# A change to a kernel

A Trainium2 kernel in Tile for eight cores. Each change is traced through the code before it is run; then its result is given, and at the end why.

## The inputs

From the reference program:

~~~python
D_MODEL = 1024
BATCH = 1
SEQ = 256
DEPTH = 1
ATTN_HEADS = 8
HEAD_DIM = 64
ATTN_WIDTH = ATTN_HEADS * HEAD_DIM
CONV_GROUPS = 8
CONV_CH = D_MODEL - ATTN_WIDTH
MIX_WIDTH = ATTN_WIDTH + CONV_CH
IN_COLS = 3 * ATTN_WIDTH + 2 * CONV_CH
CONV_KERNEL = 31
MOBA_BLOCK = 256
MOBA_TOPK = 3
Q_CHUNK = 128
NUM_BUCKETS = 32
MAX_DISTANCE = 128
D_FF = -(-8 * D_MODEL // (3 * 256)) * 256
RMS_EPS = 1e-6
LN_EPS = 1e-5
NEG_INF = -1e30
ATTN_SCALE = HEAD_DIM ** -0.5
kernel_name = 'hymba_moba_conformer_block'
_drawn_inputs = setup_float32
def setup_float32(seed: int = 0) -> dict:
    key = jax.random.key(0)
    ks = jax.random.split(key, 16)
    f32 = jnp.float32
    nrm = lambda k, shape, scale: jax.random.normal(k, shape, f32) * scale
    return {
        'x': jax.random.normal(ks[0], (BATCH, SEQ, D_MODEL), f32),
        'mix_norm_g': 1.0 + nrm(ks[1], (DEPTH, D_MODEL), 0.02),
        'w_in': nrm(ks[2], (DEPTH, D_MODEL, IN_COLS), D_MODEL ** -0.5),
        'rel_bias': nrm(ks[3], (NUM_BUCKETS, ATTN_HEADS), 0.5),
        'conv_w': nrm(ks[4], (DEPTH, CONV_KERNEL, CONV_CH), CONV_KERNEL ** -0.5),
        'conv_b': nrm(ks[5], (DEPTH, CONV_CH), 0.02),
        'conv_ln_g': 1.0 + nrm(ks[6], (DEPTH, CONV_CH), 0.02),
        'conv_ln_b': nrm(ks[7], (DEPTH, CONV_CH), 0.02),
        'w_out': nrm(ks[8], (DEPTH, MIX_WIDTH, D_MODEL), MIX_WIDTH ** -0.5),
        'ffn_norm_g': 1.0 + nrm(ks[9], (DEPTH, D_MODEL), 0.02),
        'w_gate': nrm(ks[10], (DEPTH, D_MODEL, D_FF), D_MODEL ** -0.5),
        'w_up': nrm(ks[11], (DEPTH, D_MODEL, D_FF), D_MODEL ** -0.5),
        'w_down': nrm(ks[12], (DEPTH, D_FF, D_MODEL), D_FF ** -0.5),
        'final_norm_g': 1.0 + nrm(ks[13], (D_MODEL,), 0.02),
    }
def setup_float32(seed=0):
    import zlib
    import numpy as np
    out = dict(_drawn_inputs(seed))
    spreads = {}
    factors = {'mix_norm_g': 4.926,
     'conv_b': 9.284,
     'conv_ln_g': 16.941,
     'conv_ln_b': 17.611,
     'ffn_norm_g': 4.177,
     'final_norm_g': 7.515}
    for name, (base, spread) in spreads.items():
        noise = np.random.default_rng([zlib.crc32(name.encode()), seed]).standard_normal(out[name].shape)
        drawn = base * np.exp(spread * noise) if base else spread * noise
        out[name] = __import__('jax').numpy.asarray(drawn.astype(out[name].dtype))
    for name, factor in factors.items():
        out[name] = (out[name] * factor).astype(out[name].dtype)
    return out
def setup_inputs():
    return {k: jnp.asarray(v).astype(jnp.bfloat16) for k, v in setup_float32(0).items()}
~~~

## The kernel

This version passes the check below.

~~~python
import contextlib
import math
import ml_dtypes
import numpy as np
import concourse.bass as bass
from concourse import mybir
from concourse.kernels.custom_comms.operand import DstId, remote_transfer
from concourse.libnrt import PhysicalAddress, get_dma_mask_from_physical, logical_to_physical_core_id
BF = mybir.dt.bfloat16
F32 = mybir.dt.float32
ACT = mybir.ActivationFunctionType
OP = mybir.AluOpType
AX = mybir.AxisListType
AXES = ("core_a", "core_b", "hbm")
ALL = [list(range(8))]
NEG = -1e30
def input_shard_spec():
    return {
        "rel_bias": (None, AXES),
        "conv_w": (None, None, AXES),
        "conv_b": (None, AXES),
        "conv_ln_g": (None, AXES),
        "conv_ln_b": (None, AXES),
        "w_out": (None, None, AXES),
        "ffn_norm_g": (None, AXES),
        "w_gate": (None, None, AXES),
        "w_up": (None, None, AXES),
        "w_down": (None, AXES, None),
    }
def _bucket(d):
    if d < 16:
        return d
    v = 16 + int(np.float32(np.log(np.float32(d) / np.float32(16))) / np.float32(math.log(8.0)) * np.float32(16))
    return min(v, 31)
def _consts():
    p = np.arange(128)
    a = np.zeros((128, 144), np.float32)
    a[p, 127 - p] = 1.0
    a[p, 128 + p % 16] = 1.0
    oh = np.zeros((32, 256), np.float32)
    for j in range(256):
        oh[_bucket(255 - j), j] = 1.0
    return [t.astype(ml_dtypes.bfloat16) for t in (a, oh)]
def kernel(tc, ins, outs):
    nc = tc.nc
    out = outs[0]
    pid_act = nc.scalar.partition_id()
    ca_np, oh_np = _consts()
    ca_d = nc.inline_tensor(ca_np, name="const_a")
    oh_d = nc.inline_tensor(oh_np, name="const_oh")
    def after(inst, *events):
        for e in events:
            tc.add_manual_dep(inst.ins, e.ins.name,
                              mybir.DependencyInfo(mybir.DependencyClass.Sync, mybir.DependencyReason.DATA),
                              reason="load pacing")
    with tc.sbuf_pool(name="sb", bufs=1) as sb, tc.psum_pool(name="pp", bufs=7) as pp, \
            tc.psum_pool(name="pd", bufs=1) as pdm, \
            nc.allow_non_contiguous_dma(reason="small vectors and head slices"):
        def T(name, shape, dt=F32):
            return sb.tile(shape, dt, name=name)
        def P(name, dt=F32):
            return pp.tile([128, 512 if dt == F32 else 1024], dt, name=name, tag="ps")
        coll_tiles, hg_all = {}, []
        halves = [slice(0, 64), slice(64, 128)]
        hg_parts = [halves, [slice(0, 128)]]
        for i in range(2):
            coll_tiles["st%d" % i] = T("st_all%d" % i, [128, 8, 6])
            for b in range(2):
                coll_tiles["mx%d%d" % (i, b)] = T("mx_all%d%d" % (i, b), [128, 8, 64], BF)
            hg_all.append(T("hg_all%d" % i, [128, 8, 128], BF))
            for b, c in enumerate(hg_parts[i]):
                coll_tiles["hg%d%d" % (i, b)] = hg_all[i][:, :, c]
            coll_tiles["ss%d" % i] = T("ss_all%d" % i, [128, 8, 1])
            coll_tiles["o%d" % i] = T("o_all%d" % i, [128, 1024], BF)
        coll_tiles["hr"] = T("hr_all", [128, 8, 32], BF)
        pieces = [[512, 512], [640, 384]]
        for i in range(2):
            for c, w in enumerate(pieces[i]):
                coll_tiles["pd%d%d" % (i, c)] = T("pd_all%d%d" % (i, c), [128, w], BF)
        names = [n for n in coll_tiles if n not in ("hr", "pd01")]
        with tc.manual_schedule(), contextlib.ExitStack() as stack:
            nc.scalar.preload_act_table(ACT.Exp)
            xt = T("xt", [128, 2, 1024], BF)
            g1row = T("g1row", [8, 128], BF)
            nc.sync.dma_start(out=xt[:, 0, 0:512], in_=ins["x"][0, 0:128, 0:512])
            nc.gpsimd.dma_start(out=g1row[:], in_=ins["mix_norm_g"][0].rearrange("(k p) -> k p", p=128))
            nc.sync.dma_start(out=xt[:, 0, 512:1024], in_=ins["x"][0, 0:128, 512:1024])
            nc.sync.dma_start(out=xt[:, 1], in_=ins["x"][0, 128:256, :])
            pid = nc.sync.partition_id()
            wtmp = T("wtmp", [32, 64], BF)
            rel = T("rel", [32, 1], BF)
            oh = T("oh", [32, 256], BF)
            vrow = T("vrow", [128, 320], BF)
            w_ag = T("w_ag", [128, 2, 8, 64], BF)
            w_qk = T("w_qk", [128, 8, 2, 64], BF)
            w_v = T("w_v", [128, 8, 64], BF)
            wv5 = ins["w_in"][0].rearrange("(k p) (g h c) -> p k g h c", p=128, g=5, h=8)
            def wslice(g, pid=pid):
                return wv5[:, :, g, bass.ds(pid, 1), :].rearrange("p k h c -> p k (h c)")
            identp = T("identp", [128, 384], BF)
            nc.vector.memset(identp[:], 0.0)
            dmy = T("dmy", [128, 512], BF)
            nc.vector.memset(dmy[:], 0.0)
            nc.vector.memset(vrow[:], 0.0)
            for i in range(2):
                nc.vector.memset(coll_tiles["o%d" % i][:], 0.0)
            dps = pdm.tile([128, 512], F32, name="dps")
            def warm(n, cols=512):
                for _ in range(n):
                    nc.tensor.matmul(dps[:, 0:cols], lhsT=dmy[:, 0:128], rhs=dmy[:, 0:cols], start=True, stop=True)
            nc.gpsimd.dma_start(out=wtmp[0:31], in_=ins["conv_w"][0])
            ident = identp[:, 128:256]
            nc.gpsimd.affine_select(out=ident, in_=ident, compare_op=OP.not_equal, fill=1.0,
                                    base=0, pattern=[[-1, 128]], channel_multiplier=1)
            anti = T("anti", [32, 32], BF)
            nc.gpsimd.memset(anti[:], 0.0)
            nc.gpsimd.affine_select(out=anti[:], in_=anti[:], compare_op=OP.not_equal, fill=1.0,
                                    base=-30, pattern=[[1, 32]], channel_multiplier=1)
            nc.gpsimd.dma_start(out=vrow[0:1, 0:64], in_=ins["conv_b"][0:1, :])
            mhalf = T("mhalf", [128, 1])
            nc.gpsimd.memset(mhalf[:], -0.5)
            cc = stack.enter_context(tc.collective(
                replica_groups=ALL, shared_outs=[t[:] for t in coll_tiles.values()], sems=len(names)))
            sem = dict(zip(names, cc.sems))
            sem["hr"], sem["pd01"] = sem["ss1"], sem["pd00"]
            nc.scalar.dma_start(out=w_ag[:, 1], in_=wslice(4, pid_act))
            nc.scalar.dma_start(out=w_ag[:, 0], in_=wslice(3, pid_act))
            nc.sync.dma_start(out=rel[:], in_=ins["rel_bias"][:, :])
            nc.sync.dma_start(out=oh[:], in_=oh_d[:, :])
            nc.sync.dma_start(out=w_qk[:, :, 0], in_=wslice(0))
            nc.sync.dma_start(out=w_qk[:, :, 1], in_=wslice(1))
            nc.sync.dma_start(out=w_v[:], in_=wslice(2))
            cst = T("cst", [128, 144], BF)
            nc.sync.dma_start(out=cst[:], in_=ca_d[:, :])
            wo = T("wo", [128, 8, 128], BF)
            def load_wo(b):
                return nc.sync.dma_start(out=wo[64 * b:64 * b + 64], in_=ins["w_out"][0, 512 * b:512 * b + 512, :].rearrange(
                    "(r p) n -> p r n", p=64))
            xres = T("xres", [128, 2, 128], BF)
            nc.sync.dma_start(out=xres[:], in_=ins["x"][0].rearrange("(i p) (s n) -> p i s n", p=128, s=8)[
                :, :, bass.ds(pid, 1), :].rearrange("p i s n -> p i (s n)"))
            nc.sync.dma_start(out=vrow[0:1, 64:128], in_=ins["conv_ln_g"][0:1, :])
            cb, e16 = cst[:, 0:128], cst[:, 128:144]
            U = T("U", [128, 288], BF)
            nc.vector.memset(U[:, 0:32], 0.0)
            ones_c = T("ones_c", [128, 1], BF)
            nc.vector.memset(ones_c[:], 1.0)
            rows = T("rows", [128, 2, 128], BF)
            nc.vector.memset(rows[:], 0.0)
            ones_r, half_r = rows[:, 0], rows[:, 1]
            nc.vector.memset(rows[0:1, 0], 1.0)
            nc.vector.memset(rows[0:1, 1], -0.5)
            qk = [T("qk%d" % i, [128, 192], BF) for i in range(2)]
            uu = [T("u%d" % i, [128, 192], BF) for i in range(2)]
            for i in range(2):
                nc.vector.memset(qk[i][:, 128:192], 0.0)
                nc.vector.memset(uu[i][:], 0.0)
            eps = T("eps", [128, 1])
            nc.vector.memset(eps[:], 1e-6)
            erow = T("erow", [1, 384], BF)
            nc.vector.memset(erow[:, 256:384], NEG)
            i2 = T("i2", [128, 64], BF)
            for a in range(2):
                nc.vector.tensor_copy(i2[64 * a:64 * a + 64, :], ident[64 * a:64 * a + 64, 64 * a:64 * a + 64])
            ident_h = T("ident_h", [128, 128], BF)
            nc.vector.tensor_scalar(ident_h[:], ident, 0.5, None, OP.mult)
            warm(3)
            g1 = T("g1", [128, 8])
            ssx = T("ssx", [128, 4])
            junk = T("junk", [128, 1024], BF)
            xT = T("xT", [128, 8, 256], BF)
            r = T("r", [128, 2])
            re = T("re", [128, 2])
            wdiag = T("wdiag", [128, 16, 64], BF)
            wt = T("wt", [128, 16], BF)
            def diag(eng, lo, hi):
                eng.tensor_tensor(
                    wdiag[:, lo:hi, :],
                    i2[:].unsqueeze(1).to_broadcast([128, hi - lo, 64]),
                    wt[:, lo:hi].unsqueeze(2).to_broadcast([128, hi - lo, 64]),
                    OP.mult,
                )
            def xpose(i, lo, n):
                ps = P("ps_xT", BF)
                for k in range(n):
                    nc.tensor.transpose(ps[:, 128 * k:128 * k + 128], xt[:, i, 128 * (lo + k):128 * (lo + k) + 128], ident)
                return ps
            def evict(i, lo, n, ps):
                nc.vector.tensor_tensor(
                    xT[:, lo:lo + n, 128 * i:128 * i + 128],
                    ps[:, 0:128 * n].rearrange("p (k t) -> p k t", k=n),
                    g1[:, lo:lo + n].unsqueeze(2).to_broadcast([128, n, 128]),
                    OP.mult,
                )
            def square(i, h):
                nc.scalar.activation(junk[:, 512 * h:512 * h + 512], xt[:, i, 512 * h:512 * h + 512], ACT.Square,
                                     scale=1.0 / 16, accum_out=ssx[:, 2 * i + h:2 * i + h + 1])
            def rstd1(i):
                nc.gpsimd.tensor_scalar(re[:, i:i + 1], ssx[:, 2 * i:2 * i + 1], ssx[:, 2 * i + 1:2 * i + 2], 4e-6,
                                        OP.add, OP.add)
                nc.gpsimd.tensor_tensor(r[:, i:i + 1], re[:, i:i + 1], mhalf[:], OP.pow)
            square(0, 0)
            square(0, 1)
            warm(1, 384)
            x0a = xpose(0, 0, 4)
            ps = P("ps_g1", BF)
            nc.tensor.transpose(ps[:, 0:8], g1row[:], ident[0:8, 0:8])
            nc.vector.tensor_copy(g1[:], ps[:, 0:8])
            x0b = xpose(0, 4, 2)
            x0c = xpose(0, 6, 2)
            evict(0, 0, 4, x0a)
            evict(0, 4, 2, x0b)
            ps_w = P("ps_wt")
            for a in range(2):
                nc.tensor.matmul(ps_w[64 * a:64 * a + 64, 0:16], lhsT=wtmp[0:31, :],
                                 rhs=anti[0:31].rearrange("j (s h) -> j h s", h=2)[:, a], start=True, stop=True)
            for k in range(2):
                nc.scalar.activation(xT[:, 6 + k, 0:128], x0c[:, 128 * k:128 * k + 128], ACT.Copy, scale=g1[:, 6 + k:7 + k])
            nc.scalar.copy(wt[:], ps_w[:, 0:16])
            x1a = xpose(1, 0, 4)
            x1b = xpose(1, 4, 2)
            rstd1(0)
            diag(nc.gpsimd, 0, 5)
            diag(nc.gpsimd, 5, 11)
            nc.gpsimd.dma_start(out=vrow[0:1, 128:192], in_=ins["conv_ln_b"][0:1, :])
            bones = T("bones", [128, 128], BF)
            sel = T("sel", [128, 8, 128], BF)
            diag(nc.vector, 11, 16)
            def gather(name, src, **pat):
                cc.remote_dma_broadcast_einops(coll_tiles[name][:], src, remote_sem=sem[name], **pat)
            def to_rank0(sends):
                for arm in tc.SwitchCoreId([mybir.EngineType.Pool], n=256):
                    rank = arm.logical % 8
                    dst = logical_to_physical_core_id(arm.logical - rank, arm.node_id_4 & 1, trn_type="TRN2")
                    pa = PhysicalAddress.from_phys(dst)
                    mask = get_dma_mask_from_physical(arm.pa.phys, dst)
                    free = [e for e in range(16) if mask >> e & 1]
                    per = len(free) // 8
                    for name, src in sends:
                        cc.remote_dma_fused([
                            remote_transfer(
                                dst_ids=[DstId(rid=pa.rid, pnc=pa.pnc)],
                                dma_engine_mask=sum(1 << e for e in free[per * j:per * j + per]),
                                remote_sem=sem[name].sem,
                                src=src[16 * j:16 * j + 16, :],
                                dst=coll_tiles[name][16 * rank:16 * rank + 16, 128 * j:128 * j + 128],
                            ) for j in range(8)])
                    if rank == 0:
                        total = 0
                        for q in range(8):
                            sp = logical_to_physical_core_id(arm.logical + q, arm.node_id_4 & 1, trn_type="TRN2")
                            total += bin(get_dma_mask_from_physical(sp, dst)).count("1") // 8 * 8
                        for name, src in sends:
                            cc.wait_inc(sem[name], total, acquire=[coll_tiles[name][:]])
            def arrive(name):
                cc.wait_inc(sem[name], 16, acquire=[coll_tiles[name][:]])
                return coll_tiles[name]
            def glu_mm(i, g):
                ps = P("ps_glu")
                for k in range(8):
                    nc.tensor.matmul(ps[:, 0:64], lhsT=xT[:, k, 128 * i:128 * i + 128], rhs=w_ag[:, g, k],
                                     start=(k == 0), stop=(k == 7))
                return ps
            ident_r = [T("ident_r%d" % i, [128, 256], BF) for i in range(2)]
            def glu_t(i, pg):
                th = T("th%d" % i, [128, 64])
                nc.scalar.activation(th[:], pg[:, 0:64], ACT.Tanh, scale=r[:, i:i + 1])
                return th
            def scale_ident(i):
                nc.vector.tensor_scalar(ident_r[i][:], identp[:, 127:383], r[:, i:i + 1], None, OP.mult)
            def glu_u(i, th, pa):
                nc.vector.scalar_tensor_tensor(uu[i][:, 64:128], th[:], 1.0, pa[:, 0:64], OP.add, OP.mult)
            def u_transpose(i):
                ps = P("ps_uT")
                nc.tensor.matmul(ps[:, 0:128], lhsT=uu[i][:, 64:192], rhs=ident_r[i][:, 1:129], start=True, stop=False)
                nc.tensor.matmul(ps[:, 0:128], lhsT=uu[i][:, 0:128], rhs=ident_r[i][:, 0:128], start=False, stop=(i == 0))
                if i == 1:
                    nc.tensor.matmul(ps[:, 0:128], lhsT=uu[0][:, 0:128], rhs=ident_r[0][:, 128:256], start=False, stop=True)
                return ps
            def u_evict(i, ps):
                nc.vector.tensor_copy(U[:, 32 + 128 * i:160 + 128 * i], ps[:, 0:128])
            ps_y, ygh, st_ev = [], [], []
            def conv(i, mid=None):
                ps = P("ps_y")
                nc.tensor.matmul(ps[:, 0:64], lhsT=ones_r, rhs=vrow[:, 0:64], start=True, stop=False)
                for s in range(16):
                    if s == 6 and mid is not None:
                        mid()
                    lo = 32 + 128 * i - 2 * s
                    nc.tensor.matmul(ps[:, 0:64], lhsT=U[:, lo:lo + 128], rhs=wdiag[:, s], start=False, stop=(s == 15))
                ps_y.append(ps)
                st_in = T("st_in%d" % i, [128, 6])
                st_ev.append(nc.vector.bn_stats(st_in[:], ps[:, 0:64]))
                gather("st%d" % i, st_in[:], repeat="R p f -> S p R f")
            v = T("v", [128, 2, 64], BF)
            qkT = T("qkT", [128, 2, 256], BF)
            qT, kT = qkT[:, 0], qkT[:, 1]
            def qk_half(i, a, ps):
                for k in range(8):
                    nc.tensor.matmul(ps[:, 64 * a:64 * a + 64], lhsT=xT[:, k, 128 * i:128 * i + 128],
                                     rhs=w_qk[:, k, a], start=(k == 0), stop=(k == 7))
            def qk_mm(i):
                ps = P("ps_qk")
                for a in range(2):
                    qk_half(i, a, ps)
                return ps
            def v_mm(i):
                ps = P("ps_v")
                for k in range(8):
                    nc.tensor.matmul(ps[:, 0:64], lhsT=xT[:, k, 128 * i:128 * i + 128], rhs=w_v[:, k],
                                     start=(k == 0), stop=(k == 7))
                return ps
            def v_evict(i, ps):
                nc.scalar.activation(v[:, i], ps[:, 0:64], ACT.Copy, scale=r[:, i:i + 1])
            def q_transpose(i, ps):
                nc.tensor.matmul(ps, lhsT=qk[i][:, 0:128], rhs=ident_h[:], start=True, stop=True)
            def k_transpose(i, ps):
                nc.tensor.matmul(ps, lhsT=qk[i][:, 64:192], rhs=ident, start=True, stop=True)
            def qk_evict(i, ps):
                if i == 0:
                    nc.vector.tensor_scalar(qk[i][:, 0:128], ps[:, 0:128], r[:, i:i + 1], None, OP.mult)
                else:
                    nc.scalar.activation(qk[i][:, 0:128], ps[:, 0:128], ACT.Copy, scale=r[:, i:i + 1])
            pr = [T("pr%d" % i, [128, 256], BF) for i in range(2)]
            sm = [T("sm%d" % i, [128, 2]) for i in range(2)]
            mix = [T("mix%d" % i, [128, 128], BF) for i in range(2)]
            nmax = [T("nmax%d" % i, [128, 1]) for i in range(2)]
            pT = [T("pT%d" % i, [128, 256], BF) for i in range(2)]
            mx_in = [[T("mx_in%d%d" % (i, b), [128, 64], BF) for b in range(2)] for i in range(2)]
            bias = T("bias", [128, 256], BF)
            def score(i):
                nk = 128 * (i + 1)
                ps = P("ps_s")
                mm = [(cb, bias[:, 256 - nk:256]), (qT[:, 128 * i:128 * i + 128], kT[:, 0:nk])]
                for n, (a, b) in enumerate(mm[::-1] if i == 0 else mm):
                    nc.tensor.matmul(ps[:, 0:nk], lhsT=a, rhs=b, start=(n == 0), stop=(n == 1))
                return ps
            def soften(i, ps):
                nk = 128 * (i + 1)
                nc.vector.tensor_reduce(nmax[i][:], ps[:, 0:nk], AX.X, OP.max, negate=True)
                nc.scalar.activation(pr[i][:, 0:nk], ps[:, 0:nk], ACT.Exp, bias=nmax[i][:],
                                     accum_out=sm[i][:, 0:1])
            def scale_p(i):
                nc.vector.reciprocal(sm[i][:, 1:2], sm[i][:, 0:1])
            def attend(i):
                ps = P("ps_pT")
                for j in range(i + 1):
                    nc.tensor.matmul(ps[:, 128 * j:128 * j + 128], lhsT=pr[i][:, 128 * j:128 * j + 128], rhs=ident,
                                     start=True, stop=True)
                nc.scalar.activation(pT[i][:, 0:128 * (i + 1)], ps[:, 0:128 * (i + 1)], ACT.Copy, scale=2.0)
            def collect(i):
                ps = P("ps_o")
                for j in range(i + 1):
                    nc.tensor.matmul(ps[:, 0:64], lhsT=pT[i][:, 128 * j:128 * j + 128], rhs=v[:, j],
                                     start=(j == 0), stop=(j == i))
                nc.scalar.activation(mix[i][:, 0:64], ps[:, 0:64], ACT.Copy, scale=sm[i][:, 1:2])
            def mix_out(i):
                pss = []
                for c in halves:
                    ps = P("ps_mix")
                    nc.tensor.matmul(ps[:, c], lhsT=mix[i][:], rhs=ident[:, c], start=True, stop=True)
                    pss.append(ps)
                for b, c in enumerate(halves):
                    ev = nc.vector.tensor_copy(mx_in[i][b][:], pss[b][:, c])
                    gather("mx%d%d" % (i, b), mx_in[i][b][:], repeat="R p f -> S p R f")
                mx_ev.append(ev)
            mv = [T("mv%d" % i, [128, 2]) for i in range(2)]
            rs = [T("rs%d" % i, [128, 2]) for i in range(2)]
            zz = [T("zz%d" % i, [128, 64]) for i in range(2)]
            tz = [T("tz%d" % i, [128, 64]) for i in range(2)]
            mx_ev = []
            def ln_y(i):
                y = T("ygh%d" % i, [128, 64])
                nc.vector.tensor_tensor(y[:], ps_y[i][:, 0:64], gh, OP.mult)
                ygh.append(y)
            def ln_mv(i):
                st = arrive("st%d" % i)
                nc.vector.bn_aggr(mv[i][:], st[:])
            def ln_root(i):
                nc.vector.tensor_scalar(rs[i][:, 0:1], mv[i][:, 1:2], 1e-5, None, OP.add)
                nc.gpsimd.tensor_tensor(rs[i][:, 1:2], rs[i][:, 0:1], mhalf[:], OP.pow)
            def ln_za(i):
                nc.vector.scalar_tensor_tensor(zz[i][:], gh, mv[i][:, 0:1], ygh[i][:], OP.mult, OP.subtract)
            def ln_zb(i):
                nc.vector.scalar_tensor_tensor(zz[i][:], zz[i][:], rs[i][:, 1:2], bh, OP.mult, OP.subtract)
            def ln_su(i):
                nc.vector.scalar_tensor_tensor(mix[i][:, 64:128], tz[i][:], 1.0, zz[i][:], OP.add, OP.mult)
            r2 = T("r2", [128, 2])
            hg_ev = []
            hb = T("hb", [128, 8, 32], BF)
            def out_proj(i, mid=None):
                pss = []
                hg_in = T("hg_in%d" % i, [128, 128], BF)
                for b, c in enumerate(halves):
                    if b > 0 and mid is not None:
                        mid()
                    ps = P("ps_h")
                    nc.tensor.matmul(ps[:, c], lhsT=xres[:, i], rhs=ident[:, c], start=True, stop=False)
                    mx = arrive("mx%d%d" % (i, b))
                    for q in range(8):
                        nc.tensor.matmul(ps[:, c], lhsT=wo[:, q], rhs=mx[:, q], start=False, stop=(q == 7))
                    ev = nc.vector.tensor_scalar(hg_in[:, c], ps[:, c], g2[:], None, OP.mult)
                    if b == i:
                        hg_ev.append(ev)
                    pss.append(ps)
                    for n, h in enumerate(hg_parts[i]):
                        if h.stop == c.stop:
                            gather("hg%d%d" % (i, n), hg_in[:, h], repeat="R p f -> S p R f")
                return pss
            def h_square(i, pss):
                sq = T("hsq%d" % i, [128, 128], BF)
                for ps, c in zip(pss, halves):
                    nc.scalar.activation(sq[:, c], ps[:, c], ACT.Square, scale=1.0 / 32)
                return sq
            def h_copy(i, pss):
                for b, ps in enumerate(pss):
                    n = 8 // len(pss)
                    nc.scalar.copy(hb[:, n * b:n * b + n, 16 * i:16 * i + 16],
                                   ps[:, 16 * n * b:16 * n * b + 16 * n].rearrange("p (s f) -> p s f", s=n))
            def ss_send(i, sq):
                ps = P("ps_ss")
                nc.tensor.matmul(ps[:, 0:1], lhsT=sq[:], rhs=ones_c[:], start=True, stop=True)
                ss_in = T("ss_in%d" % i, [128, 1])
                nc.vector.tensor_scalar(ss_in[:], ps[:, 0:1], 1e-6 / 8, None, OP.add)
                gather("ss%d" % i, ss_in[:], repeat="R p f -> S p R f")
            scale_ident(0)
            evict(1, 0, 4, x1a)
            square(1, 0)
            th = glu_t(0, glu_mm(0, 1))
            x1c = xpose(1, 6, 2)
            pa = glu_mm(0, 0)
            ps_rel = P("ps_rel")
            nc.tensor.matmul(ps_rel[0:1, 0:256], lhsT=rel[:], rhs=oh[:], start=True, stop=True)
            nc.scalar.copy(erow[:, 0:256], ps_rel[0:1, 0:256])
            glu_u(0, th, pa)
            evict(1, 4, 2, x1b)
            esrc = erow[:]
            esrc = bass.AP(esrc.tensor, esrc.offset, [list(esrc.ap[0]), [1, 128], [1, 256]])
            nc.sync.dma_start(out=bias[:], in_=esrc)
            wg = T("wg", [128, 8, 352], BF)
            wu = T("wu", [128, 8, 352], BF)
            wd = T("wd", [128, 3, 1024], BF)
            def load_gu(t, n, q):
                return nc.sync.dma_start(out=t[:, 2 * q:2 * q + 2],
                                         in_=ins[n][0, 256 * q:256 * q + 256, :].rearrange("(r p) n -> p r n", p=128))
            load_gu(wg, "w_gate", 0)
            nc.sync.dma_start(out=vrow[0:1, 192:320], in_=ins["ffn_norm_g"][0:1, :])
            load_wo(0)
            load_wo(1)
            square(1, 1)
            for k in range(2):
                nc.scalar.activation(xT[:, 6 + k, 128:256], x1c[:, 128 * k:128 * k + 128], ACT.Copy, scale=g1[:, 6 + k:7 + k])
            rstd1(1)
            ps = u_transpose(0)
            u_evict(0, ps)
            ps_qk0 = P("ps_qk")
            qk_half(0, 0, ps_qk0)
            def k_part():
                qk_half(0, 1, ps_qk0)
                qk_evict(0, ps_qk0)
            ps_v3 = P("ps_v3")
            v3 = T("v3", [128, 128])
            gh, bh = v3[:, 0:64], v3[:, 64:128]
            conv(0, k_part)
            nc.gpsimd.memset(sel[:], 0.0)
            sel_d = sel[:]
            sel_d = bass.AP(sel_d.tensor, sel_d.offset, [list(sel_d.ap[0]), [144, 8], [1, 16]])
            pg1 = glu_mm(1, 1)
            ps_q0, ps_k0 = P("ps_q0"), P("ps_k0")
            q_transpose(0, ps_q0[:, 0:128])
            k_transpose(0, ps_k0[:, 0:128])
            nc.vector.tensor_copy(qT[:, 0:128], ps_q0[:, 0:128])
            nc.scalar.copy(kT[:, 0:128], ps_k0[:, 0:128])
            th = glu_t(1, pg1)
            scale_ident(1)
            pa = glu_mm(1, 0)
            glu_u(1, th, pa)
            ps_v0 = v_mm(0)
            nc.tensor.matmul(ps_v3[:, 0:128], lhsT=half_r, rhs=vrow[:, 64:192], start=True, stop=True)
            s0 = score(0)
            uT1 = u_transpose(1)
            v_evict(0, ps_v0)
            nc.scalar.copy(v3[:], ps_v3[:, 0:128])
            ln_mv(0)
            soften(0, s0)
            ln_root(0)
            nc.gpsimd.tensor_copy(sel_d, e16.unsqueeze(1).to_broadcast([128, 8, 16]))
            nc.gpsimd.tensor_copy(bones[:].rearrange("p (j q) -> p j q", j=8), e16.unsqueeze(1).to_broadcast([128, 8, 16]))
            ln_y(0)
            u_evict(1, uT1)
            ln_za(0)
            ps_qk1 = qk_mm(1)
            attend(0)
            qk_evict(1, ps_qk1)
            scale_p(0)
            ln_zb(0)
            nc.scalar.activation(tz[0][:], zz[0][:], ACT.Tanh)
            ln_su(0)
            conv(1, lambda: collect(0))
            ps_qkT = P("ps_qkT")
            q_transpose(1, ps_qkT[:, 0:128])
            k_transpose(1, ps_qkT[:, 128:256])
            mix_out(0)
            nc.scalar.copy(qkT[:, :, 128:256], ps_qkT[:, 0:256].rearrange("p (a t) -> p a t", a=2))
            v_evict(1, v_mm(1))
            ps_g2 = P("ps_g2")
            nc.tensor.matmul(ps_g2[:, 0:1], lhsT=vrow[:, 192:320], rhs=ones_r[:, 0:1], start=True, stop=True)
            g2 = T("g2", [128, 1])
            nc.scalar.copy(g2[:], ps_g2[:, 0:1])
            ln_y(1)
            s1 = score(1)
            soften(1, s1)
            ln_mv(1)
            ln_root(1)
            ln_za(1)
            scale_p(1)
            warm(2)
            def mid():
                ln_zb(1)
                attend(1)
                nc.scalar.activation(tz[1][:], zz[1][:], ACT.Tanh)
            ps_h0 = out_proj(0, mid)
            ln_su(1)
            sq0 = h_square(0, ps_h0)
            warm(1)
            collect(1)
            ss_send(0, sq0)
            mix_out(1)
            warm(2)
            h_copy(0, ps_h0)
            for q in range(1, 4):
                load_gu(wg, "w_gate", q)
            for q in range(4):
                d = load_gu(wu, "w_up", q)
                if q == 0:
                    after(d, mx_ev[0])
                if q == 2:
                    after(d, hg_ev[0])
                if q == 3:
                    after(d, mx_ev[1])
            wd_l = [nc.sync.dma_start(out=wd[:, 0], in_=ins["w_down"][0, 0:128, :])]
            wd_l.append(nc.sync.dma_start(out=wd[:, 1], in_=ins["w_down"][0, 128:256, :]))
            wd_l.append(nc.sync.dma_start(out=wd[0:96, 2], in_=ins["w_down"][0, 256:352, :]))
            g3 = T("g3", [128, 128], BF)
            nc.sync.dma_start(out=g3[:], in_=ins["final_norm_g"].rearrange("(j n) -> j n", j=8).unsqueeze(1).to_broadcast(
                [8, 16, 128]))
            def rstd2(i):
                ssa = arrive("ss0") if i == 0 else coll_tiles["ss1"]
                q = r2[:, i:i + 1]
                nc.vector.tensor_reduce(q, ssa[:].rearrange("p r o -> p (r o)"), AX.X, OP.add)
                nc.gpsimd.tensor_tensor(q, q, mhalf[:], OP.pow)
            kk = [128, 128, 96]
            aT = T("aT", [128, 3, 256], BF)
            sg = [T("sg%d" % i, [128, 352]) for i in range(2)]
            aa = [T("aa%d" % i, [128, 352], BF) for i in range(2)]
            def project(w, hg, mid=None):
                ps = P("ps_gu")
                for k in range(8):
                    if k == 5 and mid is not None:
                        mid()
                    nc.tensor.matmul(ps[:, 0:352], lhsT=hg[:, k], rhs=w[:, k], start=(k == 0), stop=(k == 7))
                return ps
            def gate(i, pu):
                for m in range(3):
                    c = slice(128 * m, 128 * m + kk[m])
                    nc.vector.scalar_tensor_tensor(aa[i][:, c], pu[:, c], r2[:, i:i + 1], sg[i][:, c], OP.mult, OP.mult)
            def gate_transpose(i):
                for m in range(3):
                    n = kk[m]
                    ps = P("ps_aT")
                    nc.tensor.matmul(ps[0:n, 0:128], lhsT=aa[i][:, 128 * m:128 * m + n], rhs=ident, start=True, stop=True)
                    dst = aT[0:n, m, 128 * i:128 * i + 128]
                    if m < 2:
                        nc.vector.tensor_copy(dst, ps[0:n, 0:128])
                    else:
                        nc.scalar.copy(dst, ps[0:n, 0:128])
            def down(i, mid=None):
                tok = slice(128 * i, 128 * i + 128)
                plan = [[256, 256], [256, 256]] if i == 0 else [[256, 256, 128], [128, 128, 128]]
                lo, n = 0, 0
                for c, ws in enumerate(plan):
                    pd_in = T("pd_in%d%d" % (i, c), [128, sum(ws)], BF)
                    at = 0
                    for w in ws:
                        ps = P("ps_d")
                        for m in range(3):
                            nc.tensor.matmul(ps[:, 0:w], lhsT=aT[0:kk[m], m, tok], rhs=wd[0:kk[m], m, lo:lo + w],
                                             start=(m == 0), stop=(m == 2))
                        if n == 2 and mid is not None:
                            mid()
                        if n % 2 == 0:
                            nc.vector.tensor_copy(pd_in[:, at:at + w], ps[:, 0:w])
                        else:
                            nc.scalar.copy(pd_in[:, at:at + w], ps[:, 0:w])
                        lo, at, n = lo + w, at + w, n + 1
                    gather("pd%d%d" % (i, c), pd_in[:], rearrange="R (S p) f -> S (R p) f")
            ps_f = [None, None]
            def final_sum(i, cs):
                if 0 in cs:
                    ps_f[i] = P("ps_f")
                    nc.tensor.matmul(ps_f[i][:, 0:128], lhsT=hrc[:, i].rearrange("f s t -> f (s t)"), rhs=ident,
                                     start=True, stop=False)
                if i == 0:
                    cc.wait_inc(sem["pd00"], 32, acquire=[coll_tiles["pd00"][:], coll_tiles["pd01"][:]])
                for c in cs:
                    pd = arrive("pd%d%d" % (i, c)) if i == 1 else coll_tiles["pd0%d" % c]
                    for b in range(pieces[i][c] // 128):
                        j = sum(pieces[i][:c]) // 128 + b
                        nc.tensor.matmul(ps_f[i][:, 0:128], lhsT=sel[:, j], rhs=pd[:, 128 * b:128 * b + 128],
                                         start=False, stop=(j == 7))
            def final(i, mid=None):
                ps = ps_f[i]
                sq = T("sq%d" % i, [128, 128])
                sso = T("sso%d" % i, [128, 1], BF)
                with nc.allow_low_precision(reason="one bf16 rounding per block of a positive sum"):
                    nc.scalar.activation(sq[:], ps[:, 0:128], ACT.Square, scale=1.0 / 32, accum_out=sso[:])
                fg = T("fg%d" % i, [128, 128])
                nc.vector.tensor_tensor(fg[:], ps[:, 0:128], g3[:], OP.mult)
                ps2 = P("ps_so2")
                nc.tensor.matmul(ps2[:, 0:1], lhsT=bones[:], rhs=sso[:], start=True, stop=True)
                if mid is not None:
                    mid()
                sd = T("sd%d" % i, [128, 2])
                nc.scalar.activation(sd[:, 0:1], ps2[:, 0:1], ACT.Abs_reciprocal_sqrt, bias=eps[:])
                o_in = T("o_in%d" % i, [128, 128], BF)
                o_ev = nc.vector.tensor_scalar(o_in[:], fg[:], sd[:, 0:1], None, OP.mult)
                return o_in, o_ev
            nc.scalar.preload_act_table(ACT.Silu)
            for b in range(2):
                arrive("hg0%d" % b)
            hg0 = hg_all[0]
            ps_h1 = []
            pg0 = project(wg, hg0, lambda: ps_h1.append(out_proj(1)))
            ps_h1 = ps_h1[0]
            rstd2(0)
            after(wd_l[1], hg_ev[1])
            sq1 = h_square(1, ps_h1)
            h_copy(1, ps_h1)
            nc.scalar.activation(sg[0][:], pg0[:, 0:352], ACT.Silu, scale=r2[:, 0:1])
            pu0 = project(wu, hg0)
            ss_send(1, sq1)
            gate(0, pu0)
            gather("hr", hb[:], rearrange="R p S f -> S p R f")
            arrive("hg10")
            hg1 = hg_all[1]
            pg1 = project(wg, hg1)
            cc.wait_inc(sem["ss1"], 32, acquire=[coll_tiles["ss1"][:], coll_tiles["hr"][:]])
            rstd2(1)
            hrc = T("hrc", [128, 2, 8, 16], BF)
            hr = coll_tiles["hr"]
            nc.gpsimd.tensor_copy(hrc[:], hr[:].rearrange("f s (i t) -> f i s t", i=2))
            nc.scalar.activation(sg[1][:], pg1[:, 0:352], ACT.Silu, scale=r2[:, 1:2])
            gate_transpose(0)
            pu1 = project(wu, hg1)
            nc.scalar.preload_act_table(ACT.Abs_reciprocal_sqrt)
            gate(1, pu1)
            down(0, lambda: gate_transpose(1))
            down(1)
            final_sum(0, [0, 1])
            o0, _ = final(0, lambda: final_sum(1, [0]))
            final_sum(1, [1])
            o1, o_ev = final(1)
            to_rank0([("o0", o0), ("o1", o1)])
            for i in range(2):
                d = nc.sync.dma_start(out=out[0, 128 * i:128 * i + 128, :], in_=coll_tiles["o%d" % i][:])
                if i == 0:
                    after(d, o_ev)
~~~

## The check

Each version is built for the chip and then run in the instruction-level simulator with its race detector on. The run must end, and the outputs must be finite and agree with the reference within bounds. A version can fail by a data race, a semaphore race, a deadlock, NaN or inf, wrong values, a read of memory that it has not written, or a refusal by the build. The simulator fills memory that was never written with NaN and refuses most reads of bytes that still belong to an earlier tile. Tile gives a tile its slot at its first write; tiles of one tag take their slots in the order in which the code first writes them, while other ready work may be reordered; a deadlock over slots is found when the kernel is built. The race detector takes semaphore waits and drains, with what follows from them, as order. Queue order serves between TensorE's matmuls and transposes, except in the row-tile case below; on another engine it does not order a compute instruction's write after an earlier compute instruction's read, whatever the distance. It also counts as data races, when nothing orders them, two engines on one PSUM bank and 32-partition quadrant, reads included; two matmuls from different row tiles of one tiling mode into one bank and quadrant; and two Pool instructions in which different Q7 cores both read or both write the same 16 partitions, the cores being counted from each operand's start partition. A wait on an engine's compute instruction covers its earlier compute instructions. Most reads of SBUF or PSUM bytes last written under another tensor's name are refused, padding included.

## Change 1, to the kernel above

~~~diff
--- before.py
+++ after.py
@@ -89,7 +89,6 @@
             pid = nc.sync.partition_id()
             wtmp = T("wtmp", [32, 64], BF)
             rel = T("rel", [32, 1], BF)
-            oh = T("oh", [32, 256], BF)
             vrow = T("vrow", [128, 320], BF)
             w_ag = T("w_ag", [128, 2, 8, 64], BF)
             w_qk = T("w_qk", [128, 8, 2, 64], BF)
@@ -112,6 +111,8 @@
             ident = identp[:, 128:256]
             nc.gpsimd.affine_select(out=ident, in_=ident, compare_op=OP.not_equal, fill=1.0,
                                     base=0, pattern=[[-1, 128]], channel_multiplier=1)
+            oh = T("oh", [32, 256], BF)
+            nc.gpsimd.dma_start(out=oh[:], in_=oh_d[:, :])
             anti = T("anti", [32, 32], BF)
             nc.gpsimd.memset(anti[:], 0.0)
             nc.gpsimd.affine_select(out=anti[:], in_=anti[:], compare_op=OP.not_equal, fill=1.0,
@@ -126,7 +127,6 @@
             nc.scalar.dma_start(out=w_ag[:, 1], in_=wslice(4, pid_act))
             nc.scalar.dma_start(out=w_ag[:, 0], in_=wslice(3, pid_act))
             nc.sync.dma_start(out=rel[:], in_=ins["rel_bias"][:, :])
-            nc.sync.dma_start(out=oh[:], in_=oh_d[:, :])
             nc.sync.dma_start(out=w_qk[:, :, 0], in_=wslice(0))
             nc.sync.dma_start(out=w_qk[:, :, 1], in_=wslice(1))
             nc.sync.dma_start(out=w_v[:], in_=wslice(2))
@@ -136,10 +136,6 @@
             def load_wo(b):
                 return nc.sync.dma_start(out=wo[64 * b:64 * b + 64], in_=ins["w_out"][0, 512 * b:512 * b + 512, :].rearrange(
                     "(r p) n -> p r n", p=64))
-            xres = T("xres", [128, 2, 128], BF)
-            nc.sync.dma_start(out=xres[:], in_=ins["x"][0].rearrange("(i p) (s n) -> p i s n", p=128, s=8)[
-                :, :, bass.ds(pid, 1), :].rearrange("p i s n -> p i (s n)"))
-            nc.sync.dma_start(out=vrow[0:1, 64:128], in_=ins["conv_ln_g"][0:1, :])
             cb, e16 = cst[:, 0:128], cst[:, 128:144]
             U = T("U", [128, 288], BF)
             nc.vector.memset(U[:, 0:32], 0.0)
@@ -219,6 +215,8 @@
             nc.scalar.copy(wt[:], ps_w[:, 0:16])
             x1a = xpose(1, 0, 4)
             x1b = xpose(1, 4, 2)
+            ps_rel = P("ps_rel")
+            nc.tensor.matmul(ps_rel[0:1, 0:256], lhsT=rel[:], rhs=oh[:], start=True, stop=True)
             rstd1(0)
             diag(nc.gpsimd, 0, 5)
             diag(nc.gpsimd, 5, 11)
@@ -377,8 +375,7 @@
                 st = arrive("st%d" % i)
                 nc.vector.bn_aggr(mv[i][:], st[:])
             def ln_root(i):
-                nc.vector.tensor_scalar(rs[i][:, 0:1], mv[i][:, 1:2], 1e-5, None, OP.add)
-                nc.gpsimd.tensor_tensor(rs[i][:, 1:2], rs[i][:, 0:1], mhalf[:], OP.pow)
+                nc.gpsimd.scalar_tensor_tensor(rs[i][:, 1:2], mv[i][:, 1:2], 1e-5, mhalf[:], OP.add, OP.pow)
             def ln_za(i):
                 nc.vector.scalar_tensor_tensor(zz[i][:], gh, mv[i][:, 0:1], ygh[i][:], OP.mult, OP.subtract)
             def ln_zb(i):
@@ -426,17 +423,19 @@
             scale_ident(0)
             evict(1, 0, 4, x1a)
             square(1, 0)
+            nc.scalar.copy(erow[:, 0:256], ps_rel[0:1, 0:256])
             th = glu_t(0, glu_mm(0, 1))
+            pa = glu_mm(0, 0)
             x1c = xpose(1, 6, 2)
-            pa = glu_mm(0, 0)
-            ps_rel = P("ps_rel")
-            nc.tensor.matmul(ps_rel[0:1, 0:256], lhsT=rel[:], rhs=oh[:], start=True, stop=True)
-            nc.scalar.copy(erow[:, 0:256], ps_rel[0:1, 0:256])
             glu_u(0, th, pa)
             evict(1, 4, 2, x1b)
             esrc = erow[:]
             esrc = bass.AP(esrc.tensor, esrc.offset, [list(esrc.ap[0]), [1, 128], [1, 256]])
             nc.sync.dma_start(out=bias[:], in_=esrc)
+            nc.sync.dma_start(out=vrow[0:1, 64:128], in_=ins["conv_ln_g"][0:1, :])
+            xres = T("xres", [128, 2, 128], BF)
+            nc.sync.dma_start(out=xres[:], in_=ins["x"][0].rearrange("(i p) (s n) -> p i s n", p=128, s=8)[
+                :, :, bass.ds(pid, 1), :].rearrange("p i s n -> p i (s n)"))
             wg = T("wg", [128, 8, 352], BF)
             wu = T("wu", [128, 8, 352], BF)
             wd = T("wd", [128, 3, 1024], BF)
@@ -444,9 +443,9 @@
                 return nc.sync.dma_start(out=t[:, 2 * q:2 * q + 2],
                                          in_=ins[n][0, 256 * q:256 * q + 256, :].rearrange("(r p) n -> p r n", p=128))
             load_gu(wg, "w_gate", 0)
-            nc.sync.dma_start(out=vrow[0:1, 192:320], in_=ins["ffn_norm_g"][0:1, :])
             load_wo(0)
             load_wo(1)
+            nc.sync.dma_start(out=vrow[0:1, 192:320], in_=ins["ffn_norm_g"][0:1, :])
             square(1, 1)
             for k in range(2):
                 nc.scalar.activation(xT[:, 6 + k, 128:256], x1c[:, 128 * k:128 * k + 128], ACT.Copy, scale=g1[:, 6 + k:7 + k])
@@ -489,8 +488,10 @@
             ln_y(0)
             u_evict(1, uT1)
             ln_za(0)
-            ps_qk1 = qk_mm(1)
+            ps_qk1 = P("ps_qk")
+            qk_half(1, 0, ps_qk1)
             attend(0)
+            qk_half(1, 1, ps_qk1)
             qk_evict(1, ps_qk1)
             scale_p(0)
             ln_zb(0)
~~~

### Trace

1. The diff, in order.
   - `oh` is created later, and its load moves from `nc.sync` to `nc.gpsimd`; shape [32, 256] BF is unchanged.
   - `xres` and the `conv_ln_g` load into `vrow[0:1, 64:128]` move behind the `bias` load.
   - `ps_rel` and its matmul move up behind `x1b` (PSUM tag "ps", 7 slots).
   - `ln_root` becomes one Pool `scalar_tensor_tensor`; `rs[i][:, 0:1]` is no longer written.
   - The `erow` copy moves ahead of the Tanh; `pa` precedes `x1c`.
   - The `ffn_norm_g` load goes behind `load_wo`.
   - `qk_mm(1)` is split around `attend(0)`.

2. Is `oh` still written before its read? The new `nc.gpsimd.dma_start(out=oh[:], in_=oh_d[:, :])` stands before the collective and well before `rhs=oh[:]`. Both sides are bf16, [32, 256], so there is no cast. The destination is SBUF under the same name. Its Pool neighbours are two `affine_select` on other tiles. Tile makes the semaphore from the DMA to the matmul.

3. Can the earlier `ps_rel` matmul block a queue that must feed it? It waits on `rel` (sync DMA) and `oh` (Pool DMA). Before the `rel` load, the sync queue holds x loads and the partition id, none waiting on later TensorE work. Before the `oh` load, Pool holds the `wtmp` load and a select on `ident`, fed by a DVE memset. There is no cycle.

4. Slots of tag "ps", in the new first-write order: x0a 1, ps_g1 2, x0b 3, x0c 4, ps_w 5, x1a 6, x1b 7, ps_rel 8, glu 9, pa 10, x1c 11, uT 12, ps_qk0 13.
   - Tile 8 needs one free slot: ps_g1 is copied to `g1` and x0a is read by `evict(0, 0, 4, x0a)`, both earlier.
   - Tiles 9 to 11 find x0a and x0b (evicted) and x0c (two Copy activations, earlier) among the releases.
   - For tiles 12 and 13, ps_w (`wt` copy) and x1a (`evict(1, 0, 4, x1a)`, now before) are released too.
   - `ps_y` then finds further releases, x1b through `evict(1, 4, 2, x1b)` among them.
   Every releasing reader precedes its waiter in the code, so no slot cycle forms.

5. Does moving `ps_rel` collide in PSUM? A slot is one bank, and the old reader's release separates the old tile's transposes from the K=32 matmul. Only `ps_rel_[0:1, 0:256]` is written and only `ps_rel[0:1, 0:256]` is read; the name in the first quotation should be `ps_rel`. The Act copy waits on the matmul. `erow[:, 256:384]` keeps its earlier memset, so the `bias` DMA reads offsets up to 127 + 255 = 382, all written.

6. `vrow[0:1, 64:128]`: its first content reader is `lhsT=half_r, rhs=vrow[:, 64:192]`, after `ps_v0 = v_mm(0)`, still behind the new load. `conv(0)` reads only columns 0:64. Columns 192:320 are read at `ps_g2`, behind the moved load. The early memset covers the other partitions.

7. `xres`: `out_proj` is a closure defined earlier, but it is called first at `ps_h0 = out_proj(0, mid)`, after the assignment and the DMA. The slice uses `pid` of `nc.sync`, on the sync queue as before. `after(...)` names none of the moved loads, so no pacing edge is lost.

8. `ln_root`: the operand order matches `glu_u` (out, in0, scalar, in1, op0, op1), so it gives (var + 1e-5) ** -0.5, the value of the old pair. All operands are SBUF fp32 [128, 1] from partition 0, so Pool touches no PSUM and the cores keep their own partitions. `mv` comes from DVE `bn_aggr` and the result goes to DVE `ln_zb`, both cross-engine dependencies that Tile tracks. Column 0 of `rs` has no reader left. Is the opcode available on Pool? The passing code uses `pow` there, but never this instruction; the Trainium skill does not say. This stays as residual build risk.

9. Split QK: `qk_half(1, 0)` finishes columns 0:64, `attend(0)` writes another slot, then `qk_half(1, 1)` starts columns 64:128. Could its first matmul clear bits that half 0 needs? As the Trainium skill's PSUM page states, `first_mm` clears bits, not data; half 0 has ended at k=7, so its data stays. `qk_evict(1, ps_qk1)` comes after both halves. First-write order remains ps_qk, ps_pT.

10. `x1c` after `pa`: its readers, `evict`-like Copy activations for k = 0, 1, still follow it, and `glu_mm(1, …)` follows those.

11. No failure follows from the printed lines. The riskiest new access is the Pool `scalar_tensor_tensor`, whose data are closed by `bn_aggr(mv[i][:], st[:])` before it and the unchanged reader `rs[i][:, 1:2]`; a refusal by the build is the remaining chance. The forecast is a pass.

Verdict before the run: it passes the check (chance of passing: 80 in 100).

### Result

The version was refused by the build.

~~~text
ValueError: I-423: Engine Pool is invalid for TensorScalarPtr instruction. Must be DVE. A scalar_tensor_tensor runs only on the Vector engine (DVE), and the compiler refuses the program. Use nc.vector.scalar_tensor_tensor
~~~

## Trying a fix

I-423 says that `scalar_tensor_tensor`, built as TensorScalarPtr, runs only on the Vector engine and not on Pool. Step 8 left this question open. The one line that issues it on `nc.gpsimd` is the new body of `ln_root`, called for i = 0 and 1; the change put it in place of a DVE add and a Pool `tensor_tensor` with `OP.pow`. `glu_u`, `ln_za`, `ln_zb`, `ln_su` and `gate` issue theirs on `nc.vector`, so no other printed line has the slip. The repair can supply (var + 1e-5) ** -0.5 on Pool by instructions it accepts. `rstd1` does this already: a Pool `tensor_scalar`, then the Pool `pow`. Moving the whole instruction to `nc.vector` would rest on a DVE `pow`, which no passing line uses, and would take the root off Pool, where the change put it.

~~~diff
--- before.py
+++ after.py
@@ -376,5 +376,6 @@
                 nc.vector.bn_aggr(mv[i][:], st[:])
             def ln_root(i):
-                nc.gpsimd.scalar_tensor_tensor(rs[i][:, 1:2], mv[i][:, 1:2], 1e-5, mhalf[:], OP.add, OP.pow)
+                nc.gpsimd.tensor_scalar(rs[i][:, 0:1], mv[i][:, 1:2], 1e-5, None, OP.add)
+                nc.gpsimd.tensor_tensor(rs[i][:, 1:2], rs[i][:, 0:1], mhalf[:], OP.pow)
             def ln_za(i):
                 nc.vector.scalar_tensor_tensor(zz[i][:], gh, mv[i][:, 0:1], ygh[i][:], OP.mult, OP.subtract)
~~~

The refused instruction is gone, and both steps of the root stay on Pool. The 128 partitions start at 0 in every operand, so each Q7 core reads what it wrote, and Tile orders column 0 of `rs` between the two. One instruction per call is added, but no tile or slot. The small risks are a Pool `tensor_scalar` with None as its second scalar, and a fault in the moved loads or matmuls that the refusal hid; a pass is expected. Chance of passing: 88 in 100.

The patched version passed the check.

The run confirms the cause and that Pool takes a `tensor_scalar` with None as its second scalar; the patched version was not run on a chip. The patch cures the fault. It gives up the fusion into one instruction, but keeps the add on Pool. "take the root off Pool, where the change put it" is false: the `OP.pow` was on Pool before; the change moved only the add. The moved loads and matmuls passed together, none tested alone.

## Why change 1 failed

The rule that decides the case comes from the build's message: a `scalar_tensor_tensor` runs only on the Vector engine. Operand shapes, dtypes, semaphores and PSUM slots play no part. Before the change `ln_root` used a Vector `tensor_scalar` for the add and a Pool `tensor_tensor` for the power, and each engine accepts its instruction. The repaired pair gives the same value, (variance + 1e-5) to the power -0.5.

On a chip. The build refuses this version, so no program exists and nothing reaches a chip.

The trace in hindsight. Step 8 went wrong. It met the deciding line and asked "Is the opcode available on Pool?", but left the answer as "residual build risk", so step 11 forecast a pass. It noted that the passing code uses `pow` on Pool but never this instruction, and gave that too little weight.

The printed code gave a warning: every `scalar_tensor_tensor` in the passing kernel is issued on `nc.vector`, while Pool's compute instructions there are only `tensor_tensor`, `tensor_scalar`, `tensor_copy`, `memset` and `affine_select`. That is evidence of a limit, not proof; the rule itself comes from the message.

Step 5 misquotes `ps_rel_[0:1, 0:256]` and corrects it on the spot. In step 4 the slot list holds: seven slots, and each reuse waits on an earlier reader. Two smaller slips did not matter. Step 2 calls the Pool neighbours of the `oh` load two `affine_select`, but the next Pool instruction is `nc.gpsimd.memset(anti[:], 0.0)`. Step 3 leaves the `g1row` load out of what Pool holds before it, and that load waits on nothing. The patched version keeps the change's edits outside `ln_root` and passed with them.

To carry over. When a change issues an instruction on an engine that did not issue it before, check that this engine accepts that very instruction, not merely the ALU operation: `scalar_tensor_tensor` is for the Vector engine only.
